# A change to a kernel

A Trainium2 kernel in raw Bass. Each change is traced through the code before it is run; then its result is given, and at the end why.

## The inputs

From the reference program:

~~~python
D_MODEL = 2048
BATCH = 1
SEQ = 256
DEPTH = 1
S5_WIDTH = D_MODEL // 2
S5_GROUP = 16
S5_GROUPS = S5_WIDTH // S5_GROUP
S5_STATE = 64
S5_DT_MIN = 0.001
S5_DT_MAX = 0.1
DN_HEADS = 8
DN_DK = 128
DN_DV = 128
DN_QK_WIDTH = DN_HEADS * DN_DK
DN_V_WIDTH = DN_HEADS * DN_DV
DN_CONV = 4
DN_CHUNK = 64
DN_DT_MIN = 0.001
DN_DT_MAX = 0.1
FFN_DIM = 5632
FFN_CONV = 3
NORM_EPS = 1e-6
OFF_U = S5_WIDTH
OFF_QKV = OFF_U + 2 * DN_QK_WIDTH + DN_V_WIDTH
OFF_Z = OFF_QKV + DN_V_WIDTH
OFF_BETA = OFF_Z + DN_HEADS
OFF_ALPHA = OFF_BETA + DN_HEADS
OFF_GS = OFF_ALPHA + D_MODEL
N_IN = OFF_GS + D_MODEL
SPLITS = [OFF_U, OFF_QKV, OFF_Z, OFF_BETA, OFF_ALPHA, OFF_GS]
GRID_W = 64
CTX_LEN = 256
D_MIX = D_MODEL
D_ATTN = D_MIX // 2
D_RWKV = D_MIX - D_ATTN
HEAD_DIM = 64
N_HEADS_A = D_ATTN // HEAD_DIM
N_KV_HEADS = 4
GQA_GROUP = N_HEADS_A // N_KV_HEADS
WINDOW = 128
BLOCK = 128
BAND = BLOCK + 2 * WINDOW
ROPE_BASE = 10000.0
RWKV_HEAD = 64
N_HEADS_R = D_RWKV // RWKV_HEAD
def setup_inputs(seed=0):
    out = dict(first_inputs(seed))
    for name, value in second_inputs(seed + 1).items():
        if name != "x":
            out[name + "_2"] = value
    return out
def setup_inputs(seed=0):
    import zlib
    import numpy as np
    out = dict(_drawn_inputs(seed))
    spreads = {}
    factors = {'mix_norm_w': 4.271,
     's5_log_dt': 38.352,
     's5_a_re': 64.0,
     's5_a_im': 38.128,
     's5_b_re': 52.584,
     's5_b_im': 54.912,
     's5_c_re': 53.32,
     's5_c_im': 53.736,
     'dn_norm_w': 8.0,
     'ffn_norm_w': 3.855,
     'final_norm_w': 2.742,
     'ada_b_2': 2.781,
     'norm1_g_2': 5.249,
     'norm2_g_2': 26.113,
     'attn_sink_2': 8.0,
     'w_up_2': 13.557,
     'k_k_2': 200.0,
     'k_a_2': 5.173,
     'lnx_g_2': 172.43,
     'lnx_b_2': 200.0,
     'w0_2': 3.664}
    for name, (base, spread) in spreads.items():
        noise = np.random.default_rng([zlib.crc32(name.encode()), seed]).standard_normal(out[name].shape)
        drawn = base * np.exp(spread * noise) if base else spread * noise
        out[name] = jnp.asarray(drawn.astype(out[name].dtype))
    for name, factor in factors.items():
        out[name] = (out[name] * factor).astype(out[name].dtype)
    return out
~~~

## The kernel

This version passes the check below. Parts that the changes do not touch are left out, as marked.

~~~python
import concourse.bass as bass
from concourse import mybir
from contextlib import ExitStack
import numpy as np
F32 = mybir.dt.float32
F32R = mybir.dt.float32r
U32 = mybir.dt.uint32
ALU = mybir.AluOpType
ACT = mybir.ActivationFunctionType
AX = mybir.AxisListType
ds = bass.ds
P = 128
T = 256
D = 2048
KD = D // P
# ... lines 16 to 20 left out
C = 64
# ... lines 22 to 30 left out
class Steps:
    def __init__(self, sem, names):
        self.sem, self.names, self.k = sem, names, 0
    def did(self, name):
        assert self.names[self.k % len(self.names)] == name, (self.names[self.k % len(self.names)], name)
        self.k += 1
        return self.sem
    def at(self, i, name):
        return self.sem, i * len(self.names) + (self.names.index(name) + 1)
    def before(self, i, bodies=1):
        return self.sem, i * (bodies * len(self.names))
PHASES = [("w_in", 18), ("glu", 4), ("dn_proj", 2), ("w_out", 4), ("ffn_up", 22), ("ffn_down", 12),
          ("w_in2", 10), ("w_out2", 4), ("ffn_up2", 22), ("ffn_down2", 12)]
ROUND0, _r = {}, 0
for _n, _c in PHASES:
    ROUND0[_n] = _r
# ... lines 47 to 50 left out
TURN0, _t = {}, 0
for _n, _c in PHASES:
    TURN0[_n] = _t
# ... lines 54 to 65 left out
def program(nc, d):
    ctx = ExitStack()
    with ctx:
        base = (nc.sbuf_base + 63) // 64 * 64
        def sb(name, shape, offset, dt=F32):
            return nc.alloc_sbuf_tensor_at(name, [P] + list(shape), dt, offset=base + int(offset * KB))
# ... lines 72 to 91 left out
        H0, A0, TMP = 87.75, 119.75, 191.75
# ... lines 93 to 166 left out
        hi_ready, lo_ready, used = sem("hi_ready"), sem("lo_ready"), sem("used")
# ... lines 168 to 179 left out
        sa = steps("split_act", "hi0 hi1 hi2 hi3")
        sv = steps("split_dve", "lo0 lo1 lo2 lo3")
# ... lines 182 to 186 left out
        def load_round(sp, src, rnd, n, first=False, chunks=range(4), ring=4):
# ... lines 188 to 206 left out
        def products(pe, rnd, k, tiles, bank, act_hi, act_lo, first, last, turn=None, split=None):
# ... lines 208 to 210 left out
            for n, (s, t) in enumerate(tiles):
                if split is not None and n % 4 == 0:
                    pe.wait_ge(*sv.at(split, f"lo{t // 4}"))
                hi = w_hi[:, k % 4, s * P:s * P + P]
                lo = w_lo[:, k % 4, s * P:s * P + P]
# ... lines 216 to 222 left out
        def wide_products(pe, rnd, k, tiles, bank, pair, first, last, turn=None, split=None):
            if turn is not None:
                pe.wait_ge(free[bank], turn)
            pe.wait_ge(lo_ready, rnd * 8 + k + 1)
            for n, (s, t) in enumerate(tiles):
                if split is not None and n % 4 == 0:
                    pe.wait_ge(*sv.at(split, f"lo{t // 4}"))
                hi = w_hi[:, k % 4, s * P:s * P + P]
                lo = w_lo[:, k % 4, s * P:s * P + P]
                pe.matmul(halves(bank), hi, pair[:, :, t, :], start=first and n == 0, stop=False)
                mm = pe.matmul(po[bank][:, 0:T], lo, pair[:, 0, t, :], start=False, stop=last and n == len(tiles) - 1)
            return mm
        def project_wide(pe, phase, rounds, pair, split=None, first=0):
            with pe.Fori(first, rounds) as i:
                rnd = i + ROUND0[phase]
                for k in range(8):
                    o, half = k // 2, k % 2
                    turn = i + TURN0[phase] if half == 0 else None
                    wide_products(pe, rnd, k, [(s, half * 8 + s) for s in range(8)], o, pair,
                                  half == 0, half == 1, turn, split if k < 2 else None).then_inc(used, 1)
# ... lines 243 to 254 left out
        def project_down(pe, phase, first=0, last=4, under=None, ready=None):
# ... lines 256 to 299 left out
        def scaled_dve(dve, q, w, out, r, x=x):
            for t in range(4 * q, 4 * q + 4):
                last = dve.scalar_tensor_tensor(out[:, t, :], x[:, t, :], w(t), r, ALU.mult, ALU.mult)
            last.then_inc(nb_v.did(HQ[q]), 1)
        def split_quarter_act(act, q, out_hi, n, shift=None, h=hf):
            act.wait_ge(*nb_v.at(n, HQ[q]))
            if shift is None:
                last = act.activation(out_hi[:, 4 * q:4 * q + 4, :], h[:, 4 * q:4 * q + 4, :], ACT.Copy)
            else:
                for t in range(4 * q, 4 * q + 4):
                    last = act.activation(out_hi[:, t, :], h[:, t, :], ACT.Identity, bias=shift(t))
            last.then_inc(sa.did(f"hi{q}"), 1)
        def split_quarter_dve(dve, m, q, out_lo, out_hi, shift=None, h=hf):
            s = slice(4 * q, 4 * q + 4)
            dve.wait_ge(*sa.at(m, f"hi{q}"))
            if shift is None:
                last = dve.tensor_tensor(out_lo[:, s, :], h[:, s, :], out_hi[:, s, :].bitcast(F32), ALU.subtract)
            else:
                for t in range(4 * q, 4 * q + 4):
                    last = dve.scalar_tensor_tensor(out_lo[:, t, :], h[:, t, :], shift(t),
# ... lines 320 to 327 left out
        def split_act(act, m, out_hi, n, shift=None):
            for q in range(4):
# ... lines 330 to 333 left out
                else:
                    for t in range(4 * q, 4 * q + 4):
                        last = act.activation(out_hi[:, t, :], hf[:, t, :], ACT.Identity, bias=shift(t))
# ... lines 337 to 426 left out
        def ada_dve(dve, b, out):
            dve.wait_ge(ada_cols, b + 1)
            m = out[:, 0:8].rearrange("p (n s) -> p n s", s=2)
            last = dve.tensor_tensor(mod[:, 4 * b:4 * b + 4], m[:, :, 0], pcol("ada_b", 4 * b, 4), ALU.add)
            if b < 8:
                last = dve.tensor_tensor(modc[:, 4 * b:4 * b + 4], m[:, :, 1], pcol("ada_b", 4 * b, 4), ALU.add)
# ... lines 433 to 463 left out
        def pieces(pe, phase, rounds, r_off, act_hi, act_lo, k_tiles, bank, guard):
            per = 8 if k_tiles == 8 else 4
            for i in range(rounds):
                rnd = ROUND0[phase] + r_off + i
                for k in range(8):
# ... lines 469 to 473 left out
                    for s in range(8):
                        t = half * 8 + s
                        hi, lo = (w[:, k % 4, s * P:s * P + P] for w in (w_hi, w_lo))
                        first, end = half == 0 and s == 0, (k_tiles == 8 or half == 1) and s == 7
# ... lines 478 to 803 left out
            dve.tensor_scalar(n_r[S], pa[0][S, 0:T], EPS, n_s[S, 0:1], ALU.add, ALU.mult).then_inc(unv.did("eps"), 1)
# ... lines 805 to 841 left out
        def rows_dve(dve, link):
# ... lines 843 to 858 left out
            for c in range(NCH):
                last = dve.tensor_tensor_scan(d_rows[H8, 0, c * C:c * C + C], ones[H8, 0:C],
# ... lines 861 to 907 left out
        def lower(ap, b, first=0):
# ... lines 909 to 911 left out
        def narrow(bank, first=0):
# ... lines 913 to 978 left out
        def yd(part, t, tiles=1):
# ... lines 980 to 987 left out
        def dn_act(act, i):
# ... lines 989 to 995 left out
            for a in range(2):
                for t in range(2):
                    m = a * 2 + t
                    last = act.activation(d_bv[:, m, :], pa[3][:, m * P:m * P + P], ACT.Copy,
# ... lines 1000 to 1040 left out
        def dn_dve(dve, i):
# ... lines 1042 to 1047 left out
            for a in range(2):
                for t in range(2):
                    m = 2 * a + t
                    last = dve.tensor_scalar(d_e1[:, m, :], pa[0][:, m * C:m * C + C],
                                             d_cols[:, t, 0, 2 * i + a:2 * i + a + 1], 0.0, ALU.subtract, ALU.min)
            last.then_inc(dnv.did("df"), 1)
# ... lines 1054 to 1063 left out
            for a in range(2):
                for t in range(2):
                    m = a * 2 + t
                    last = dve.tensor_scalar(d_kd[:, m, :], pa[3][:, m * P:m * P + P],
                                             d_cols[:, t, 2, 2 * i + a:2 * i + a + 1], None, ALU.mult)
            last.then_inc(dnv.did("kd"), 1)
# ... lines 1070 to 1073 left out
            dve.tensor_tensor(i_a[:], narrow(pa[0]), i_a[:], ALU.mult).then_inc(dnv.did("at"), 1)
# ... lines 1075 to 1081 left out
            for c in range(NCH):
# ... lines 1083 to 1086 left out
                dve.tensor_tensor(d_ur[r], bv, pa[0][r, 0:2 * P].rearrange("p (a n) -> p a n", a=2),
                                  ALU.subtract).then_inc(dnv.did(f"ur{c}"), 1)
# ... lines 1089 to 1092 left out
                for a in range(2):
                    last = dve.scalar_tensor_tensor(d_s[:, a, :], d_s[:, a, :], d_el[:, a, c:c + 1],
                                                    pa[3][:, a * P:a * P + P], ALU.mult, ALU.add)
                last.then_inc(dnv.did(f"st{c}"), 1)
# ... lines 1097 to 1174 left out
        def dn_glu_act(act):
            for i in range(4):
                dn = dn_act(act, i)
                for t in range(DN_TURNS):
# ... lines 1179 to 1181 left out
                    if t >= 6 and t % 6 == 0:
                        k = t // 3 - 1
                        act.wait_ge(used, glu_round(i) * 8 + k + 1)
                        if i or k > 1:
                            act.wait_ge(*glu_v.before(i * 4 + k // 2))
# ... lines 1187 to 1217 left out
        def dn_proj_pe(pe):
            def tiles(i, k, some):
                for t in some:
                    hi, lo = (w[:, k % 4, t * P:t * P + P] for w in (w_hi, w_lo))
# ... lines 1222 to 1225 left out
            def ready(i, k):
                pe.wait_ge(free[k % 4], i * 2 + (TURN0["dn_proj"] + k // 4))
                pe.wait_ge(lo_ready, (i + ROUND0["dn_proj"]) * 8 + k + 1)
# ... lines 1229 to 1233 left out
            for k in range(3):
                tiles(0, k, (6, 7)).then_inc(used, 1)
            for i in range(2):
                for k in range(0 if i else 3, 8):
                    ready(i, k)
                    tiles(i, k, range(8)).then_inc(used, 1)
        def w_out_first_pe(pe):
            def piece(k):
                o, half = k // 2, k % 2
                return wide_products(pe, ROUND0["w_out"], k, [(s, half * 8 + s) for s in range(8)], o, mg, half == 0, half == 1,
                                     TURN0["w_out"] if half == 0 else None)
            pe.wait_ge(mrg_lo, 8)
            piece(0).then_inc(used, 1)
            piece(2)
            pe.wait_ge(mrg_lo, 16)
            piece(1).then_inc(used, 2)
            for k in range(3, 8):
                piece(k).then_inc(used, 1)
# ... lines 1252 to 1260 left out
        zr = sb("zr", [8, T], H0)
        q = sb("q", [8, T], H0 + 8)
        ts0 = sb("ts0", [28], A0 + 78)
        AT = A0 + 78.25
# ... lines 1265 to 1273 left out
        t_s = [sb(f"t_s{e}", [4, T2], A0 + 8 * e) for e in range(2)]
        t_pt = [sb(f"t_pt{e}", [4, 4, P], A0 + 16 + 8 * e) for e in range(2)]
        def pair(name, shape, offset, size):
            return [sb(f"{name}{e}", shape, offset + e * size) for e in range(2)]
        R2, R3, R4, RAW = H0 + 16, A0 + 68, A0 + 78.25, 32
        k_s, k_a, k_kd = pair("k_s", [T], A0, 1), pair("k_a", [T], A0 + 2, 1), pair("k_kd", [T], A0 + 4, 1)
        k_cs, k_gi = pair("k_cs", [T], A0 + 6, 1), pair("k_gi", [T], A0 + 8, 1)
        k_nt = pair("k_nt", [4, C], A0 + 8, 1)
        k_bo = k_a[0]
        k_bh, k_kh = pair("k_bh", [T], A0 + 12, 1), pair("k_kh", [T], A0 + 14, 1)
        j_a = {x: pair(f"j_a_{x}", [4, C], A0 + 16 + 2 * n, 1) for n, x in enumerate("cl")}
        j_inv = {x: pair(f"j_inv_{x}", [4, C], A0 + 20 + 2 * n, 1) for n, x in enumerate("cl")}
        j_p, j_work = pair("j_p", [4, C], 76, 1), pair("j_work", [4, C], 78, 1)
        k_ah, k_g = pair("k_ah", [4, T], A0 + 24, 4), pair("k_g", [4, T], R2, 4)
# ... lines 1288 to 1297 left out
        k_rst, k_rows, k_gt = (sb(n, [T], R4 + o) for o, n in enumerate(("k_rst", "k_rows", "k_gt")))
        k_oka, k_pick = sb("k_oka", [8], R4 + 9.5), sb("k_pick", [P], A0 + 10)
        n_sqs = sb("n_sqs", [2, T2], H0 + 20)
        n_rows, n_sel = sb("n_rows", [T], H0 + 24), sb("n_sel", [64], H0 + 25)
        k_bv = sb("k_bv", [2, T], R4 + 3)
        k_y, k_ln = sb("k_y", [T], R4 + 5), sb("k_ln", [T], R4 + 6)
# ... lines 1304 to 1310 stand in the diff
        xc_in = sem("xc_in")
        att_in, rwk_in = sem("att_in"), sem("rwk_in")
        k_up_in, k_gate_in = sem("k_up_in"), sem("k_gate_in")
        rop = steps("rope_pe", "rot")
        rov = steps("rope_dve", "sin cos add")
        vtp, vta = sem("att_v_pe"), sem("att_v_act")
# ... lines 1317 to 1321 left out
        PERIOD = ("O C V C P O V C V O P C O V C O V P C V C O P V O C P O V C P V C P V C P V C P").split()
        def by_chunk(first, per_chunk, x):
# ... lines 1324 to 1327 left out
            return " ".join(first + out)
# ... lines 1329 to 1333 left out
        pre_v = {x: steps(f"pre_v_{x}", "cs0 cs1 an0 ah0 an1 ah1"
                          + lat(x, " rh0 rh1 bo0 bo2") + " im0 im1 nt0 nt1 " + lat(x, "ab0 ab1 ak0 ak1 ") + "kk"
                          + lat(x, " bv")) for x in "cl"}
        pre_g = {x: steps(f"pre_g_{x}", " ".join(f"kd{e} b0{e} b1{e} kh{e}" for e in range(2))) for x in "cl"}
# ... lines 1338 to 1345 left out
        po_p, po_a, po_v = steps("po_p", "mean gate var"), steps("po_a", "y0 gt sq sqrt"), \
            steps("po_v", "y1 yc eps rec n1 n2 out")
# ... lines 1348 to 1351 left out
        X, I, inv_bank = (pa[2], po[2]), (pa[0], po[0], pa[1], po[1]), (pa[3], po[3])
# ... lines 1353 to 1357 left out
        def project2(pe):
            def piece(rnd, k, o, half, wide, turn):
                tiles = [(s, half * 8 + s) for s in range(8)]
                if not wide:
                    return products(pe, rnd, k, tiles, o % 4, hx_hi, hx_lo, half == 0, half == 1, turn)
                if turn is not None:
                    pe.wait_ge(free[o % 4], turn)
                pe.wait_ge(lo_ready, rnd * 8 + k + 1)
                for n, (s, t) in enumerate(tiles):
                    hi, lo = (w[:, k % 4, s * P:s * P + P] for w in (w_hi, w_lo))
                    if o == 0 and n % 4 == 0:
                        pe.wait_ge(*sv.at(3, f"lo{t // 4}"))
                    for w, part in ((lo, 1), (hi, 0), (hi, 1)):
                        mm = pe.matmul(po[o % 4][:].rearrange("p (s t) -> p s t", s=2), w, hh[:, :, part, t, :],
                                       start=half == 0 and n == 0 and w is lo,
                                       stop=half == 1 and n == 7 and w is hi and part == 1)
                return mm
            under = under_q_pe(pe)
            for r in range(10):
                for k in range(8):
# ... lines 1378 to 1382 left out
                    piece(r + ROUND0["w_in2"], k, k // 2, k % 2, wide, turn).then_inc(used, 1)
                    if r >= 6:
                        next(under)
        def shifted(dve, out, src, n, wide, at, inc):
            if wide:
                out, src = (v.rearrange("p (s t) -> p s t", s=2) for v in (out, src))
# ... lines 1389 to 1392 left out
            dve.tensor_scalar(out, src, ts0[:, n], None, ALU.mult).then_inc(shift_sum, 1)
# ... lines 1394 to 1407 left out
        def under_q_pe(pe):
            for s in range(32):
# ... lines 1410 to 1419 left out
                if s in ROPE_AT:
# ... lines 1421 to 1423 left out
                    pe.wait_ge(*rov.before(n))
# ... lines 1425 to 1434 left out
        def under_q_act(act):
            for s in range(32):
                if s + 1 in NORM_AT:
                    j = NORM_AT[s + 1]
                    if j == 0:
                        act.wait_ge(used, (ROUND0["w_in2"] + 6) * 8)
# ... lines 1441 to 1454 left out
        def under_q_dve(dve):
            for s in range(32):
                if s == 4:
                    dve.wait_ge(used, (ROUND0["w_in2"] + 6) * 8)
# ... lines 1459 to 1476 left out
                    dve.tensor_tensor(tile, tile, t_rot[:], ALU.add).then_inc(rov.did("add"), 1)
# ... lines 1478 to 1532 left out
        def att_query_act(act, b, bank):
            act.wait_ge(*otp.at(b, "o"))
            act.activation(q[:, b, :], bank[:, 0:T], ACT.Copy).then_inc(ota.did("q"), 1)
        def att_act(act, b):
            for n in range(4):
# ... lines 1538 to 1540 left out
                act.activation(t_pt[b % 2][:, n], quarters(turn_bank(b, n)), ACT.Copy).then_inc(ata.did(f"t{n}"), 1)
# ... lines 1542 to 1545 left out
        def att_scores_dve(dve, b):
# ... lines 1547 to 1558 left out
            dve.tensor_tensor(st[3], sink, st[0], ALU.subtract).then_inc(asv.did("d"), 1)
# ... lines 1560 to 1573 left out
        def ffn_up_act(act, phase, f, round_act):
            def body(i, rnd, k):
# ... lines 1576 to 1580 left out
                if k % 4 == 3:
                    act.wait_ge(ff_prod, j + (KF * f + 1))
                    settle(act)
                    act.activation(f_hi[:, ds(j, 1), :], conv_v[:], ACT.Copy).then_inc(ff_hi, 1)
            round_act(act, phase, 22, body)
        def ffn_up_dve(dve, phase, f, round_dve, conv):
            def body(i, rnd, k):
# ... lines 1588 to 1590 left out
                if k % 4 == 1:
                    dve.wait_ge(used, rnd * 8 + k + 1)
# ... lines 1593 to 1602 left out
                if k % 4 == 3:
                    dve.wait_ge(used, rnd * 8 + k + 1)
# ... lines 1605 to 1615 left out
                    dve.tensor_tensor(f_lo[:, ds(j, 1), :], conv_v[:], f_hi[:, ds(j, 1), :].bitcast(F32),
                                      ALU.subtract).then_inc(ff_lo, 1)
# ... lines 1618 to 1638 left out
        def ffn_down_dve(dve, phase, final=False):
            def body(i, final):
                for q in range(24):
                    rnd = i * 3 + (ROUND0[phase] + q // 8)
                    if q % 6 == 5:
                        o = q // 6
                        xt = x[:, ds(i * 4 + o, 1), :].rearrange("p a t -> p (a t)")
                        dve.wait_ge(used, rnd * 8 + q % 8 + 1)
# ... lines 1647 to 1654 left out
        def half(a):
            return slice(64 * a, 64 * a + 64)
# ... lines 1657 to 1672 left out
                load(j, 2, k_gate_in)
            sp.wait_ge(*po_p.at(6, "gate"))
            load(7, 2, k_gate_in)
        def woven(**streams):
            for turn in PERIOD:
# ... lines 1678 to 1684 stand in the diff
                woven(C=chunk(eng, j, "l", q), V=inverse(eng, j + 1, "c"), P=prep(eng, j + 1, "l", 1 - q))
            woven(P=prep(eng, 0, "c", 0))
            woven(V=inverse(eng, 0, "c"), P=prep(eng, 0, "l", 0))
            tile(0, 0, False)
            with eng.Fori(0, 3) as i:
# ... lines 1690 to 1696 stand in the diff
        def inv_no(j, x):
            return j * 2 + (x == "l")
        def cols_of(x):
            return slice(off(x), off(x) + T)
        def two(bank, first=0):
            return bank[:, first:first + T].rearrange("p (n c) -> p n c", n=2)
        def first_unit(j, x):
            return isinstance(j, int) and j == 0 and x == "c"
        def prep_pe(pe, j, x, q):
            A, V, Q = pre_a[x], pre_v[x], pre_p[x]
            H, U = cols_of(x), slot(x, q)
            pe.wait_ge(k_up_in, j * 16 + 16)
            if x == "l":
                pe.wait_ge(*pre_v["c"].at(j, "kk"))
            elif not first_unit(j, x):
                pe.wait_ge(*pre_v["l"].at(j - 1, "kk"))
            settle(pe)
            for n, name in enumerate("sa"):
# ... lines 1715 to 1726 left out
            for e in range(2):
                pe.wait_ge(*pre_g[x].at(j, f"kh{e}"))
                if e:
                    pe.wait_ge(*A.at(j, "vt"))
                elif behind:
                    pe.wait_ge(*po_v.at(j - 2, "eps"))
                for m, src in enumerate((k_bh, k_kh)):
                    for n in range(2):
                        o = (2 * m + n) * P
                        mm = pe.transpose(I[3 - e][:, o:o + P], src[e][:, n * P:n * P + P], ident[:])
# ... lines 1737 to 1805 left out
        def prep_act(act, j, x, q):
# ... lines 1807 to 1811 left out
            for n, (out, col) in enumerate(((k_s, "w0"), (k_a, "a0"))):
                for e in range(2):
                    act.wait_ge(*Q.at(j, f"a{e}"))
                    settle(act)
                    act.activation(out[e][:], I[e][:, n * T:n * T + T], ACT.Sigmoid,
                                   bias=par[:, ds(j + (COL[col] + 8 * e), 1)]).then_inc(A.did(f"{'sa'[n]}{e}"), 1)
# ... lines 1818 to 1825 left out
            act.activation(k_vt[:, B], two(I[2]), ACT.Copy).then_inc(A.did("vt"), 1)
# ... lines 1827 to 1838 left out
            for e in range(2):
                act.wait_ge(*Q.at(j, f"nv{e}"))
                act.activation(k_nv[e][:, U], two(I[2 + e]), ACT.Copy).then_inc(A.did(f"nv{e}"), 1)
            yield
            yield
        def prep_pool(pool, j, x, q):
            A, G = pre_a[x], pre_g[x]
            H = cols_of(x)
            if x == "l":
                pool.wait_ge(*pre_v["c"].at(j, "kk"))
            elif not first_unit(j, x):
                pool.wait_ge(*pre_v["l"].at(j - 1, "kk"))
# ... lines 1851 to 1866 left out
        def prep_dve(dve, j, x, q):
            A, V, Q = pre_a[x], pre_v[x], pre_p[x]
            H, U = cols_of(x), slot(x, q)
            def signal(ins, name):
                ins.then_inc(V.did(name), 1)
# ... lines 1872 to 1890 left out
            if x == "l":
# ... lines 1892 to 1894 left out
                dve.wait_ge(*pre_g[x].at(j, "kh1"))
# ... lines 1896 to 1942 left out
        def inverse_act(act, j, x):
            yield
        def inverse_dve(dve, j, x):
            dve.wait_ge(*pre_v[x].at(j, "im1"))
# ... lines 1947 to 1953 left out
        def chunk_pe(pe, j, x, q):
            A, V, Q = ch_a[x], ch_v[x], ch_p[x]
            U = slot(x, q)
            for s in range(NCH):
                zero, end = x == "c" and s == 0, x == "l" and s == NCH - 1
                if s == 0:
# ... lines 1960 to 1963 left out
                    elif not isinstance(j, int) or j > 0:
                        pe.wait_ge(*po_v.at(j - 1, "y1"))
                if not zero:
                    for e in range(2):
                        c = order(e)[s]
                        if s:
                            pe.wait_ge(*V.at(j, f"sa{e}_0" if x == "c" and s == 1 else f"sb{e}_{s - 1}"))
# ... lines 1971 to 2008 left out
        def chunk_act(act, j, x, q):
            for s in range(NCH):
                for e in range(2):
                    if (x == "c" and s == 0) or (x == "l" and s == NCH - 1):
                        continue
                    last = order(e)[s] * C + (C - 1 if e == 0 else 0)
                    if s == 0:
                        act.wait_ge(*ch_v["c"].at(j, f"sb{e}_{NCH - 1}"))
                    else:
                        act.wait_ge(*ch_v[x].at(j, f"sa{e}_0" if x == "c" and s == 1 else f"sb{e}_{s - 1}"))
# ... lines 2019 to 2021 left out
                for e in range(2):
                    r = half(order(e)[s] % 2)
                    act.wait_ge(*ch_p[x].at(j, f"u{e}_{s}"))
                    act.activation(k_u[e][r], X[e][r, P:2 * P], ACT.Copy).then_inc(ch_a[x].did(f"u{e}_{s}"), 1)
                yield
                yield
        def chunk_dve(dve, j, x, q):
            V, Q = ch_v[x], ch_p[x]
            U = slot(x, q)
            for s in range(NCH):
# ... lines 2032 to 2042 left out
                for e in range(2):
# ... lines 2044 to 2046 left out
                    last = c * C + (C - 1 if e == 0 else 0)
                    g = k_g[e][:, U, last:last + 1]
                    dve.wait_ge(*Q.at(j, f"d{e}_{s}"))
                    if zero:
                        dve.tensor_scalar(k_S[e][:], X[e][:, 0:P], g, None, ALU.mult).then_inc(V.did(f"sa{e}_{s}"), 1)
# ... lines 2052 to 2056 left out
        def post_pe(pe, j, q):
            yield
            pe.wait_ge(*po_v.at(j, "y1"))
# ... lines 2060 to 2070 left out
        def post_act(act, j, q):
            act.wait_ge(*ch_p["l"].at(j, f"d0_{NCH - 1}"))
            act.activation(k_y[:], X[0][:, T:T2], ACT.Copy).then_inc(po_a.did("y0"), 1)
            yield
            act.wait_ge(*po_p.at(j, "gate"))
            act.activation(k_gt[:], I[2][:, 0:T], ACT.Copy).then_inc(po_a.did("gt"), 1)
            yield
            act.wait_ge(*po_v.at(j, "yc"))
# ... lines 2079 to 2081 left out
            act.wait_ge(*po_v.at(j, "eps"))
            act.activation(k_ln[:], k_ln[:], ACT.Sqrt).then_inc(po_a.did("sqrt"), 1)
            yield
        def post_dve(dve, j, q):
            def then(ins, name):
                ins.then_inc(po_v.did(name), 1)
                dve.wait_ge(*po_v.at(j, name))
# ... lines 2089 to 2092 left out
            dve.tensor_tensor(k_y[:], X[1][:, T:T2], k_y[:], ALU.add).then_inc(po_v.did("y1"), 1)
# ... lines 2094 to 2096 left out
            dve.wait_ge(*po_v.at(j, "y1"))
            dve.scalar_tensor_tensor(k_y[:], I[3][:, 0:T], -1.0 / 64, k_y[:], ALU.mult, ALU.add).then_inc(po_v.did("yc"), 1)
# ... lines 2099 to 2101 left out
            dve.tensor_scalar(k_ln[:], I[3][:, 0:T], 1.0 / 64, 64e-5, ALU.mult, ALU.add).then_inc(po_v.did("eps"), 1)
            yield
            dve.wait_ge(*po_a.at(j, "sqrt"))
            dve.reciprocal(k_ln[:], k_ln[:]).then_inc(po_v.did("rec"), 1)
            yield
            dve.wait_ge(*po_v.at(j, "rec"))
# ... lines 2108 to 2110 left out
            zr_j = zr[:, ds(j, 1), :].rearrange("p a t -> p (a t)")
            dve.wait_ge(*po_a.at(j, "gt"))
            dve.tensor_tensor(zr_j, k_gt[:], k_y[:], ALU.mult).then_inc(po_v.did("out"), 1)
            yield
        def first_keys_dve(dve):
            dve.wait_ge(rows_rec, 1)
            dve.tensor_copy(k_rows[0:32], n_rows[0:32]).then_inc(home, 1)
            dve.tensor_scalar(k_oka[:], pcol("k_a", 0, 8), -1.0, 1.0, ALU.mult, ALU.add).then_inc(home, 1)
            for e in range(2):
                dve.memset(X[e][:, 0:P], 0.0).then_inc(home, 1)
            dve.wait_ge(home, 5)
            dve.sem_inc(k0v.did("zero"), 1)
            dve.wait_ge(*k0p.at(0, "norm"))
# ... lines 2124 to 2133 stand in the diff
            sp.wait_ge(*ata.before(8))
            sp.wait_ge(*atp.before(8))
            rk_loads(sp)
            sp.wait_ge(*po_v.before(8))
        def ctx_shift(t):
# ... lines 2139 to 2141 left out
        def down_and_norms_act(act):
            for i in range(4):
                for q in range(24):
                    split_hi(act, i * 3 + (ROUND0["ffn_down"] + q // 8), q % 8 + LOOK, down_width(q + LOOK))
# ... lines 2146 to 2173 left out
        def down_and_norms_dve(dve, link):
# ... lines 2175 to 2180 left out
            for i in range(4):
                for q in range(24):
                    rnd = i * 3 + (ROUND0["ffn_down"] + q // 8)
                    if q % 6 == 5:
                        o = q // 6
                        n = i * 4 + o
                        dve.wait_ge(used, rnd * 8 + q % 8 + 1)
# ... lines 2188 to 2229 left out
            for t in range(KD):
                ins = dve.scalar_tensor_tensor(x[:, t, :], x[:, t, :], pcol("final_norm", t), rstd_c, ALU.mult, ALU.mult)
            ins.then_inc(x_rec, 1)
# ... lines 2233 to 2241 left out
        def block2_pool(pool):
            pool.wait_ge(used, 8 * ROUND0["w_out"])
            for n in range(4):
                late_load(pool, n)
            pool.wait_ge(used, 8 * ROUND0["ffn_down"])
# ... lines 2247 to 2249 left out
            pool.wait_ge(*sv.at(3, "lo3"))
# ... lines 2251 to 2254 left out
            pool.wait_ge(*ata.before(8))
            pool.wait_ge(*atp.before(8))
            for t, n in ((k_masks, "k_masks"), (k_bd, "k_bd"), (k_rst, "k_rst")):
                pool.dma_start(t[:], d[n]).then_inc(rwk_in, 16)
            phases(pool, prep_pool, idle, idle, idle)
            for n in range(196, 256):
                late_load(pool, n)
        def block2_act(act, round_act):
            def on_kv(i, rnd, k):
                if k % 2:
                    act.wait_ge(used, rnd * 8 + k + 1)
                    settle(act)
                    act.activation(kv[:, ds(k // 2, 1), :], po[k // 2][:], ACT.Copy).then_inc(free[k // 2], 1)
# ... lines 2268 to 2272 left out
            for r in range(6, 10):
                for k in range(8):
                    rnd = r + ROUND0["w_in2"]
                    split_hi(act, rnd, k + LOOK)
                    if r < 8 and k % 2:
                        act.wait_ge(used, rnd * 8 + k + 1)
                        act.activation(q[:, (r - 6) * 4 + k // 2, :], po[k // 2][:, 0:T], ACT.Copy).then_inc(free[k // 2], 1)
# ... lines 2280 to 2283 left out
            att_query_act(act, 7, turn_bank(8, 0))
            act.activation(zl[:, 0, :], zl[:, 0, :], ACT.Tanh).then_inc(low_a, 1)
            act.activation(zg[:, 0, :], zg[:, 0, :], ACT.Sigmoid).then_inc(low_a, 1)
            act.activation(zg[:, 1, :], zg[:, 1, :], ACT.Sigmoid).then_inc(low_a, 1)
            norm_pick(act, 0).then_inc(home, 1)
# ... lines 2289 to 2298 stand in the diff
                split_quarter_act(act, n, h_hi, 3, lambda t: mod[:, 48 + t:49 + t])
            ffn_up_act(act, "ffn_up2", 1, round_act)
            ffn_down_act(act, "ffn_down2", True)
            root_act(act, 4)
        def block2_dve(dve, round_dve, conv):
            def link(ins):
                ins.then_inc(dv, 1)
                cc[0] += 1
                dve.wait_ge(dv, cc[0])
            dve.wait_ge(*sv.at(3, "lo3"))
            link(dve.tensor_tensor(ts0[:], pcol("ts_prev", 0, 28), pcol("ts_next", 0, 28), ALU.add))
            link(dve.tensor_scalar(ts0[:], ts0[:], -1.0, 1.0, ALU.mult, ALU.add))
            def shift_round(dst, n0, base_n, at0, wide=True):
                def body(i, rnd, k):
                    if k % 2:
                        o = k // 2
                        dve.wait_ge(used, rnd * 8 + k + 1)
# ... lines 2316 to 2320 left out
            def low_round(i, rnd, k):
                if k % 2:
                    o = k // 2
                    dve.wait_ge(used, rnd * 8 + k + 1)
                    out = zl[:, o, :] if o < 2 else zg[:, o - 2, :]
                    n = 16 + o if o < 2 else 24 + o
                    shifted(dve, out, po[o][:, 0:T2 if o < 2 else T], slice(n, n + 1), o < 2, i * 8 + (32 + 2 * o), free[o])
# ... lines 2328 to 2331 left out
            for r in range(6):
                for k in range(8):
                    rnd = r + ROUND0["w_in2"]
# ... lines 2335 to 2345 left out
            for r in range(6, 10):
                for k in range(8):
                    rnd = r + ROUND0["w_in2"]
                    if r >= 8 and k % 2:
                        o, n = k // 2, (r - 8) * 4 + k // 2
                        dve.wait_ge(used, rnd * 8 + k + 1)
                        shifted(dve, zr[:, n, :], po[o][:, 0:T], slice(18 + n, 19 + n), False, 40 + 2 * n, free[o])
# ... lines 2353 to 2357 left out
            all_freed(dve, "w_out2")
            late_dve(dve, 3, 9, pa[3])
            att_scores_dve(dve, 0)
            att_scores_dve(dve, 1)
            for b in range(8):
                att_sum_dve(dve, b)
                if b < 6:
                    att_scores_dve(dve, b + 2)
                att_scale_dve(dve, b)
# ... lines 2367 to 2378 stand in the diff
                    xt = x[:, ds(i * 4 + o, 1), :].rearrange("p a t -> p (a t)")
                    dve.wait_ge(used, rnd * 8 + k + 1)
                    add_gated_halves(dve, xt, o, mod[:, ds(i * 4 + (32 + o), 1)], "w_out2", i)
                    sum_dve(dve, i, o, 2)
            dve.wait_ge(late_read, 4)
            mix_scales(dve, link, 0, mod[:, 64:80], "norm2")
            sum_start_dve(dve)
            round_dve(dve, "w_out2", 4, on_out)
# ... lines 2387 to 2390 left out
            late_dve(dve, 12, 4, pa[3])
            dve.wait_ge(late_read, 5)
            dve.wait_ge(ff_lo, 2 * KF)
            sum_start_dve(dve)
            ffn_down_dve(dve, "ffn_down2", True)
# ... lines 2396 to 2401 stand in the diff
            all_freed(pe, "w_out2")
            pe.wait_ge(*rov.before(10))
            pe.wait_ge(vta, 2)
            pe.wait_ge(late_read, 4)
            att_scores_pe(pe, 0)
# ... lines 2407 to 2410 left out
            att_turn_pe(pe, 7, turn_bank(8, 0))
            pe.wait_ge(*ota.at(7, "q"))
            pe.wait_ge(low_a, 3)
            pe.wait_ge(rwk_in, 48)
            pe.wait_ge(*k0v.at(0, "zero"))
# ... lines 2416 to 2422 stand in the diff
                if n < 4:
                    late_columns(pe, 12 + n, pa[3][:, 8 * n:8 * n + 8])
            project_down(pe, "ffn_down2", 0, 1, ready=2 * KF)
            project_down(pe, "ffn_down2", 1, 4)
            sum_pe(pe, 3)
# ... lines 2428 to 2432 left out
        def load_phase(sp, phase, name, rounds, first=False, between=None, after=None):
            if first:
                load_round(sp, chunk_rows(name), 0, 0, first=True)
            elif between is not None:
                load_round(sp, chunk_rows(name), ROUND0[phase], 0, chunks=(0, 1))
                between(sp)
                load_round(sp, chunk_rows(name), ROUND0[phase], 0, chunks=(2, 3))
            elif after is not None:
                load_round(sp, chunk_rows(name), ROUND0[phase], 0, chunks=(0, 1), ring=after)
                sp.wait_ge(ada_used, 4 * ADA_S5)
                load_round(sp, chunk_rows(name), ROUND0[phase], 0, chunks=(2, 3))
            with sp.Fori(1 if first or between is not None or after is not None else 0, rounds) as i:
                load_round(sp, chunk_rows(name), i + ROUND0[phase], i * 4)
        def load_gates_and_ada(sp):
            w_in = chunk_rows("w_in")
            for n in range(S5_N + 2):
                if n < S5_N:
                    load_round(sp, w_in, ROUND0["w_in"] + 10 + n // 4, (10 + n // 4) * 4,
                               chunks=(n % 4,), ring=4 if n < 2 else 2)
                if n == 2:
                    sp.wait_ge(hi_ready, (ROUND0["w_in"] + 10) * 8)
                    sp.wait_ge(lo_ready, (ROUND0["w_in"] + 10) * 8)
# ... lines 2455 to 2457 left out
        def load_glu(sp):
            for n in range(16):
                load_round(sp, chunk_rows("glu"), ROUND0["glu"] + n // 4, n // 4 * 4, chunks=(n % 4,), ring=2)
        def load_down(sp, phase, name):
            src = down_rows(name)
            with sp.Fori(0, 4) as i:
                for q in range(12):
# ... lines 2465 to 2469 left out
                    sp.dma_start(raw[:, c, 0:w], src(i * 4 + o, s, w)).then_inc(landed[c], 16)
# ... lines 2471 to 2487 left out
        def _(pool):
            s5_pool(pool)
            pool.wait_ge(used, 144)
            pool.dma_start(d_masks[:], d["k_masks"]).then_inc(mask_in, 16)
            pool.wait_ge(used, 8 * ROUND0["dn_proj"])
# ... lines 2493 to 2495 left out
        def _(act):
# ... lines 2497 to 2517 left out
            for r in range(2):
                for k in range(8):
                    split_hi(act, r, k + LOOK)
                    if k % 2:
                        act.wait_ge(used, r * 8 + k + 1)
                        act.activation(u[:, r * 4 + k // 2, :], evacuate(k // 2), ACT.Copy).then_inc(free[k // 2], 1)
# ... lines 2524 to 2535 left out
            for r in (8, 9):
                for k in range(8):
                    split_hi(act, r, k + LOOK)
                    if k % 2:
                        act.wait_ge(used, r * 8 + k + 1)
# ... lines 2541 to 2544 left out
            for h in range(2):
                act.activation(ys_hi[:, 4 * h:4 * h + 4, :], u[:, 4 * h:4 * h + 4, :], ACT.Copy).then_inc(branch_done, 1)
# ... lines 2547 to 2549 left out
            def on_merge(i, rnd, k):
# ... lines 2551 to 2553 left out
                act.activation(m_hi[:, o, :], gates[:, o, :], ACT.Copy).then_inc(mrg_a, 1)
# ... lines 2555 to 2563 left out
        def _(dve):
            def link(ins):
                ins.then_inc(dv, 1)
# ... lines 2567 to 2588 left out
            for q in range(5):
                if q < 4:
                    for t in range(4 * q, 4 * q + 4):
                        last = dve.scalar_tensor_tensor(hf[:, t, :], x[:, t, :], pcol("mix_norm", t), rstd[:],
                                                        ALU.mult, ALU.mult)
                    last.then_inc(nv.did(HQ[q]), 1)
# ... lines 2595 to 2602 left out
            def conv(dve, out, src, w, taps, at):
                ins = dve.tensor_scalar(out, src[:, 0:T], w(taps - 1), None, ALU.mult)
                for n, j in enumerate(range(taps - 2, -1, -1)):
                    s = taps - 1 - j
                    ins.then_inc(conv_sum, 1)
                    dve.wait_ge(conv_sum, at + (n + 1))
                    ins = dve.scalar_tensor_tensor(out[:, s:T], src[:, 0:T - s], w(j), out[:, s:T],
                                                   ALU.mult, ALU.add)
                return ins
            def on_qkv(i, rnd, k):
                if k % 2:
                    o = k // 2
                    dve.wait_ge(used, rnd * 8 + k + 1)
# ... lines 2616 to 2618 left out
            dve.wait_ge(*sv.at(0, "lo3"))
# ... lines 2620 to 2631 left out
            dve.wait_ge(used, 144)
            dve.tensor_copy(d_hot[H8], ident[H8, 0:8].unsqueeze(2).broadcast_to([HEADS, 8, P])).then_inc(dn_wide, 1)
            for h in range(2):
                dve.wait_ge(branch_done, h + 1)
                dve.tensor_tensor(ys_lo[:, 4 * h:4 * h + 4, :], u[:, 4 * h:4 * h + 4, :],
                                  ys_hi[:, 4 * h:4 * h + 4, :].bitcast(F32), ALU.subtract).then_inc(branch_lo, 1)
# ... lines 2638 to 2641 left out
            def on_merge(i, rnd, k):
                n = i * 8 + k
                dve.wait_ge(used, rnd * 8 + k + 1)
                dve.wait_ge(*mrg_v.before(n))
# ... lines 2646 to 2655 left out
            def on_out(i, rnd, k):
                if k % 2:
                    o = k // 2
                    xt = x[:, ds(i * 4 + o, 1), :].rearrange("p a t -> p (a t)")
                    dve.wait_ge(used, rnd * 8 + k + 1)
# ... lines 2661 to 2670 left out
        def _(pe):
# ... lines 2672 to 2679 left out
            def w_in_rounds(rounds, stream):
                for r in rounds:
                    for k in range(8):
                        o, half = k // 2, k % 2
                        products(pe, r, k, [(s, half * 8 + s) for s in range(8)], o, h_hi, h_lo, half == 0, half == 1,
                                 r + TURN0["w_in"] if half == 0 else None, 0 if r == 0 and k < 2 else None).then_inc(used, 1)
# ... lines 2686 to 2737 left out
def constants():
# ... lines 2739 to 2745 left out
    before = same & (t[:, None] < t[None, :])
# ... lines 2747 to 2829 left out
    out["w_out2"] = tiles(np.concatenate([w_out[q_cols], w_out[1024:]], 0))
# ... lines 2831 to 2880 left out
~~~

## The check

Each version is built for the chip and then run in the instruction-level simulator with its race detector on. The run must end, and the outputs must be finite and agree with the reference within bounds. A version can fail by a data race, a semaphore race, a deadlock, NaN or inf, wrong values, a read of memory that it has not written, or a refusal by the build. The simulator fills memory that was never written with NaN and refuses most reads of bytes that still belong to an earlier tile. The race detector takes semaphore waits and drains, with what follows from them, as order. Queue order serves between TensorE's matmuls and transposes, except in the row-tile case below; on another engine it does not order a compute instruction's write after an earlier compute instruction's read, whatever the distance. It also counts as data races, when nothing orders them, two engines on one PSUM bank and 32-partition quadrant, reads included; two matmuls from different row tiles of one tiling mode into one bank and quadrant; and two Pool instructions in which different Q7 cores both read or both write the same 16 partitions, the cores being counted from each operand's start partition. A wait on an engine's compute instruction covers its earlier compute instructions. Most reads of SBUF or PSUM bytes last written under another tensor's name are refused, padding included.

## Change 1, to the kernel above

~~~diff
--- before.py
+++ after.py
@@ -1304,7 +1304,7 @@
         k_kk = sb("k_kk", [T2], R4 + 7)
         k_u = [sb("k_u0", [P], R3 + 7.25), sb("k_u1", [P], R4 + 9)]
         k_S, k_ur = pair("k_S", [P], 84.5, 0.5), pair("k_ur", [P], 85.5, 0.5)
-        om = sb("om", [2, KD, T], A0, F32R)
+        om = sb("om", [2, KD, T], A0 + 32, F32R)
         o_hi, o_lo = om[:, 0], om[:, 1]
         def order(e):
             return range(NCH) if e == 0 else range(NCH - 1, -1, -1)
@@ -1678,7 +1678,7 @@
                 stream = streams.get(turn)
                 if stream is not None:
                     next(stream, None)
-        def phases(eng, prep, inverse, chunk, post):
+        def phases(eng, prep, inverse, chunk, post, split=None):
             def tile(j, q, behind=True):
                 woven(C=chunk(eng, j, "c", q), V=inverse(eng, j, "l"), P=prep(eng, j + 1, "c", 1 - q),
                       O=post(eng, j - 1, 1 - q) if behind else None)
@@ -1690,7 +1690,7 @@
                 tile(i * 2 + 1, 1)
                 tile(i * 2 + 2, 0)
             woven(C=chunk(eng, 7, "c", 1), V=inverse(eng, 7, "l"), O=post(eng, 6, 0))
-            woven(C=chunk(eng, 7, "l", 1))
+            woven(C=chunk(eng, 7, "l", 1), O=split(eng) if split is not None else None)
             woven(O=post(eng, 7, 1))
         def slot(x, q):
             return 2 * q + (x == "l")
@@ -2124,10 +2124,38 @@
             dve.scalar_tensor_tensor(k_kk[:, 0:T], zk[:, 0, 0:T], pcol("k_k"), pa[1][:, 0:T], ALU.mult, ALU.mult)\
                .then_inc(k0v.did("kk"), 1)
             dve.wait_ge(*k0v.at(0, "kk"))
+        O_PARTS = ((0, 4, None), (4, 4, 0), (8, 4, 1), (12, 2, 2), (14, 2, 3))
+        def o_src(t, n):
+            return q[:, t:t + n, :] if t < 8 else zr[:, t - 8:t - 8 + n, :]
+        def o_hi_act(act, t, n, name):
+            ins = act.activation(o_hi[:, t:t + n, :], o_src(t, n), ACT.Copy)
+            if name is not None:
+                ins.then_inc(sa.did(f"hi{name}"), 1)
+        def o_lo_dve(dve, t, n, name):
+            if name is not None:
+                dve.wait_ge(*sa.at(4, f"hi{name}"))
+            else:
+                dve.wait_ge(*sa.at(4, "hi0"))
+            ins = dve.tensor_tensor(o_lo[:, t:t + n, :], o_src(t, n), o_hi[:, t:t + n, :].bitcast(F32), ALU.subtract)
+            if name is not None:
+                ins.then_inc(sv.did(f"lo{name}"), 1)
+        def o_split_act(act):
+            act.wait_ge(*pre_v["l"].before(8))
+            act.wait_ge(*pre_g["l"].before(8))
+            act.wait_ge(*po_v.before(6))
+            for part in O_PARTS[:4]:
+                o_hi_act(act, *part)
+                yield
+        def o_split_dve(dve):
+            yield
+            yield
+            for part in O_PARTS[:4]:
+                o_lo_dve(dve, *part)
+                yield
         def rk_act(act):
-            phases(act, prep_act, inverse_act, chunk_act, post_act)
+            phases(act, prep_act, inverse_act, chunk_act, post_act, o_split_act)
         def rk_dve(dve):
-            phases(dve, prep_dve, inverse_dve, chunk_dve, post_dve)
+            phases(dve, prep_dve, inverse_dve, chunk_dve, post_dve, o_split_dve)
         def rk_pe(pe):
             phases(pe, prep_pe, inverse_pe, chunk_pe, post_pe)
         def load_recurrence(sp):
@@ -2289,10 +2317,7 @@
             act.wait_ge(home, 5)
             rk_act(act)
             act.wait_ge(*po_v.before(8))
-            for n, src in enumerate((q, zr)):
-                for m in range(2):
-                    s = slice(8 * n + 4 * m, 8 * n + 4 * m + 4)
-                    act.activation(o_hi[:, s, :], src[:, 4 * m:4 * m + 4, :], ACT.Copy).then_inc(sa.did(f"hi{2 * n + m}"), 1)
+            o_hi_act(act, *O_PARTS[4])
             round_act(act, "w_out2", 4, lambda i, rnd, k: sum_act(act, "w_out2", i, k // 2, 2) if k % 2 else None)
             root_act(act, 3)
             for n in range(4):
@@ -2367,12 +2392,7 @@
             dve.wait_ge(rwk_in, 48)
             first_keys_dve(dve)
             rk_dve(dve)
-            for n, src in enumerate((q, zr)):
-                for m in range(2):
-                    s = slice(8 * n + 4 * m, 8 * n + 4 * m + 4)
-                    dve.wait_ge(*sa.at(4, f"hi{2 * n + m}"))
-                    dve.tensor_tensor(o_lo[:, s, :], src[:, 4 * m:4 * m + 4, :], o_hi[:, s, :].bitcast(F32), ALU.subtract)\
-                       .then_inc(sv.did(f"lo{2 * n + m}"), 1)
+            o_lo_dve(dve, *O_PARTS[4])
             def on_out(i, rnd, k):
                 if k % 2:
                     o = k // 2
@@ -2396,6 +2416,20 @@
             root_dve(dve, 4)
             for n in range(4):
                 scaled_dve(dve, n, lambda t: pcol("final2", t), x, rstd[:])
+        def w_out2_first_pe(pe):
+            def piece(k, some=range(8), first=True, last=True):
+                o, half = k // 2, k % 2
+                return wide_products(pe, ROUND0["w_out2"], k, [(s, half * 8 + s) for s in some], o, om,
+                                     half == 0 and first, half == 1 and last, TURN0["w_out2"] if half == 0 else None)
+            pe.wait_ge(*sv.at(4, "lo0"))
+            piece(0).then_inc(used, 1)
+            piece(2)
+            pe.wait_ge(*sv.at(4, "lo2"))
+            piece(1, range(6), last=False)
+            pe.wait_ge(*sv.at(4, "lo3"))
+            piece(1, (6, 7), first=False).then_inc(used, 2)
+            for k in range(3, 8):
+                piece(k).then_inc(used, 1)
         def block2_pe(pe):
             pe.wait_ge(*sv.at(2, "lo3"))
             project2(pe)
@@ -2416,7 +2450,8 @@
             pe.matmul(pa[1][:, 0:T], k_pick[0:32], k_rows[0:32], start=True, stop=True).then_inc(k0p.did("norm"), 1)
             pe.wait_ge(*k0v.at(0, "kk"))
             rk_pe(pe)
-            project_wide(pe, "w_out2", 4, om, split=4)
+            w_out2_first_pe(pe)
+            project_wide(pe, "w_out2", 4, om, first=1)
             sum_pe(pe, 2)
             for n in range(5):
                 project_wide(pe, "ffn_up2", (6, 11, 16, 21, 22)[n], h_pair, split=5, first=(0, 6, 11, 16, 21)[n])
~~~

### Trace

1. Hunks in order.
 - `om` moves from `A0` to `A0 + 32`. It is [2, 16, 256] F32R, 32 KiB per partition, so it now covers A0+32 to A0+64.
 - `phases` gains `split`, woven as stream O beside `chunk(eng, 7, "l", 1)`.
 - `O_PARTS`, `o_src`, `o_hi_act`, `o_lo_dve` and two generators are added. They touch `q`, `zr`, `om`, `sa` and `sv` (turn 4).
 - `rk_act` and `rk_dve` pass the generators.
 - The ACT and DVE split loops after the recurrence shrink to part 4.
 - `w_out2_first_pe` is new: round 0 of w_out2 in the order 0, 2, 1, 3 to 7, into `po[0..3]`. `project_wide` then starts at 1 and loses `split=4`.

2. Does the new place of `om` hit live bytes? The printed names end or begin outside it: `k_ah` is a pair of 4 KiB at A0+24, ending at A0+32. R3 is A0+68 and R4 is A0+78.25. `q` and `zr` sit at H0 to H0+16, which ends well below A0 = H0+32. The definitions at 1252-1260 are left out, so buffers between A0+32 and A0+64 cannot be named. Nothing printed overlaps; this place stays open and carries no verdict.

3. Are the source tiles ready when read? Parts 0 and 1 read `q` 0 to 7, parts 2 and 3 read `zr` 0 to 3 and 4 to 5, part 4 reads `zr` 6 to 7. `post_dve` writes `zr` at index j with "out", the last name of `po_v`. `act.wait_ge(*po_v.before(6))` means j = 0 to 5 are complete, which is tiles 0 to 5. Part 4 comes after `act.wait_ge(*po_v.before(8))`. `q` was written by ACT in `att_query_act`, before `home` and the recurrence; the PE and DVE work since then hangs on later ACT steps. `po_v` at 6 turns also follows from them. DVE reads of `zr` come after `sa.at(4, ...)`, hence after ACT's waits. Sources are ordered.

4. Do the step names run in order? `sa` is "hi0 hi1 hi2 hi3". Part 0 has name None and gives no increment; part 1 gives hi0, part 2 hi1, part 3 hi2, part 4 hi3. `did` asserts hold on ACT. On DVE part 0 waits for hi0, which is ACT's part 1, later on the same engine than part 0's write, so it covers it. `sv` follows as lo0 to lo3. Values at turn 4 are 17, 18, 19 and 20. The names agree with one engine each.

5. Can the generators stall the weave? ACT's waits are for prep of j = 7 ("l" of `pre_v` and `pre_g`, eight turns) and for post of j = 5. Prep of tile 7 "l" runs in `tile(6, 0)`'s second weave, and post 5 in its first; both are issued ahead of the last chunk on every engine. DVE's waits on `sa` hi0 need only those. No printed cycle appears. `o_split_act` has four trips and `next(stream, None)` stops on exhaustion; PERIOD has ten O letters, so all four parts are issued, DVE's two leading yields included.

6. Tile indices in `w_out2_first_pe`. Piece 0 (half 0) reads `om` tiles 0 to 7 after lo0, which covers parts 0 and 1. Piece 2 is also half 0, bank `po[1]`, tiles 0 to 7. Piece 1 on `range(6)` reads 8 to 13 after lo2 (parts 2 and 3); tiles 14 and 15 follow lo3. Data of `om` is therefore ready for each matmul.

7. Accumulation and counts. Piece 0 starts bank `po[0]` with start at n == 0. Piece 1 continues it: `half == 0 and first` is false both times, and stop falls only on the second part. Piece 2 starts `po[1]` in a different bank, so its clearing of has_written bits does not reach `po[0]`; the Trainium skill's PSUM page gives the zero region as one bank. `used` gets 1, 2, then five times 1, total 8, as the round needs; the 2 comes after pieces 2 and 1 are both issued.

8. Now the banks. The removed `split=4` made the PE wait on lo0 of turn 4, whose hi came after `act.wait_ge(*po_v.before(8))`. So formerly the first w_out2 matmul was behind all of post 7. What orders it now? lo0 (17) is issued by DVE inside the weave of chunk 7 "l", before `woven(O=post(eng, 7, 1))`. So lo0 says nothing of post 7.

9. Which banks does post 7 still read? `I = (pa[0], po[0], pa[1], po[1])`, so `I[3]` is `po[1]`. `post_dve` has `scalar_tensor_tensor(k_y[:], I[3][:, 0:T], ...)` for "yc", and then `dve.tensor_scalar(k_ln[:], I[3][:, 0:T], 1.0 / 64, 64e-5, ...)` for "eps". The second reads the result of PE's "var" step in `post_pe`. PE's last steps for j = 7 are mean, gate and var.

10. After var, PE's queue goes to `w_out2_first_pe`. It waits for `sv.at(4, "lo0")`, already met in the preceding weave. Piece 0 waits `free[0]` at `TURN0["w_out2"]` and `lo_ready`, and writes `po[0]` = `I[1]`, whose printed readers are in prep; that is covered by post and prep waits. Piece 2 waits `free[1]` at the same turn and `lo_ready` for k = 2, then writes `po[1]` with start.

11. Does either wait cover "eps" of j = 7? `free[1]` at that turn was counted by the w_in2 evacuations; block2_pe calls `all_freed(pe, "w_out2")` before attention, so it is long met. `lo_ready` could help if k = 2 weights were loaded after `sp.wait_ge(*po_v.before(8))` in `load_recurrence`. But `load_phase` loads `chunks=(0, 1)` ahead of `between(sp)`, and the splits run LOOK ahead (`split_hi(act, rnd, k + LOOK)` in w_in2's last round). With four chunks and eight k per round, chunks 0 and 1 are k = 0 to 3. The call of `load_phase` for w_out2 and LOOK's value are left out, yet the order 0, 2, 1 before lo3 only pays if these are early.

12. Could `post_pe` itself end by waiting for eps? Lines 2060-2070 are left out. Elsewhere the reuse of `I[3]` is guarded at the consumer: `prep_pe` has `pe.wait_ge(*po_v.at(j - 2, "eps"))` before transposing into `I[3 - e]`. That wait would be needless if `post_pe` closed with one. The new consumer of the bank has no such line.

13. Is "eps" covered later? `sv.at(4, "lo3")` comes after `rk_dve`, so it covers eps, but it stands behind `piece(2)` in the PE queue. `po_v` is waited nowhere in `w_out2_first_pe`. So PE's write of `po[1]` and DVE's read of `po[1]`, all partitions, are unordered. The sixteen matmuls of piece 0 give some distance in time only. The PSUM page of the Trainium skill says two engines on one bank and quadrant must be guarded by semaphore, reads included.

14. Remaining banks: `po[2]` and `po[3]` are first written by pieces 4 and 6, behind lo3, so X and the inverse banks are covered. Weighing up: the open place is `om`'s bytes beside the left-out buffers, which would also show as a race. The printed fault is the missing order between `tensor_scalar(k_ln, I[3] ...)` of j = 7 and `piece(2)`. The forecast is a data race on bank `po[1]`.

Verdict before the run: it fails with a data race (chance of passing: 14 in 100).

### Result

The version failed with a data race.

~~~text
PsumBankConflict: PSUM bank conflict (core 0): DVE READ(po1) and the earlier PE WRITE(po1) both use PSUM bank 1, partitions 0-31, and nothing orders them: the earlier instruction is PE instruction #17660 and engine DVE is only synchronized with PE instructions through #17642.
Prior Instruction I-27110 :  PE Matmult out=[dt.float32@po1_set:[[512, 128], [1, 256]]] in=[dt.float32r@om_220_set:[[8192, 128], [1, 256]], dt.float32r@w_lo_52_set+2048:[[4096, 128], [1, 128]]] start_tensor_calc=False stop_tensor_calc=False tile_size=(128, 128) tile_position=(0, 0) 
Current Instruction I-11880 : DVE TensorScalarPtr wait:S[po_p]>=24 out=[dt.float32@k_ln_212_set:[[256, 128], [1, 256]]] in=[dt.float32@po1_set:[[512, 128], [1, 256]], 0.015625, 0.00064] op0=AluOpType.mult reverse0=False op1=AluOpType.add reverse1=False apply_transpose=False is_tensor_scalar_addr=False is_scalar_tensor_tensor=False is_tensor_tensor_scan=False negate_second_output=False  update:S[po_v]++1
~~~

## Trying a fix

Steps 9 to 13 found this. In the message, `po1` is `I[3]`; DVE's `S[po_p]>=24` is "var" of j = 7, so this is its "eps" read; PE #17660 is a `piece(2)` product. PE needs `po_v.at(7, "eps")`, count 52, before `piece(2)`.

~~~diff
--- before.py
+++ after.py
@@ -2424,4 +2424,5 @@
             pe.wait_ge(*sv.at(4, "lo0"))
             piece(0).then_inc(used, 1)
+            pe.wait_ge(*po_v.at(7, "eps"))
             piece(2)
             pe.wait_ge(*sv.at(4, "lo2"))
~~~

The wait puts the "eps" read, and the earlier "yc" read, before every write of `po[1]` in this round. DVE's "eps" needs only "var", already ahead in PE's queue, so no cycle arises. `piece(0)` stays in front, and banks 2 and 3 follow lo3. A second fault could lie in left-out weight loads or in later bytes of `om`; the run got past the weave that first writes `om`, which favours a pass. Chance of passing: 88 in 100.

The patched version passed the check.

The pass confirms the order "eps" before `piece(2)`; the patched version was not run on a chip. The patch cures the fault. It gives up `piece(2)` running ahead of "eps"; `piece(1, range(6))`, which writes only `po[0]`, waits behind it too, and issuing that first is untested. Forecast: "needs only "var"" is too narrow: "yc", earlier in DVE's queue, waits for "y1", which reads ACT's "y0". The conclusion of no cycle holds: `post_pe` already has PE wait for "y1", and the patched run ended.

## Why change 1 failed

Two engines must not use one PSUM bank and 32-partition quadrant without an order between them, reads included; the message reports such a pair, and the Trainium skill's PSUM page gives the rule. Here the order must put the PE write after the read, because `piece(2)` overwrites what "eps" reads. Before the change, lo0 of turn 4 needed hi0, which ACT issued after `po_v.before(8)`, so `split=4` held PE behind all of post 7.

On a chip, an overlap raises `PSUM_COLLISION`, and a late read gets product sums in place of the variance; how often is not run.

The trace in hindsight. Steps 8 to 13 decided it: lo0 precedes post 7, and `piece(2)` reuses the bank that "eps" reads. Step 5 is wrong in "PERIOD has ten O letters"; the string holds eight. DVE's generator needs six turns for its two bare yields and four parts, so all are still issued. Its "need only those" is too narrow as well: ACT issues hi0 behind `chunk_act` steps of the same weave, so DVE's wait needs those too; the patched run ended, so no deadlock comes of it.

Steps 11 and 12 rested on left-out lines: early weights, and no closing wait in `post_pe`. The message settles both for this pair, since the write came before the read unordered. Step 2's open doubt about `om` at its new place is settled for the checker by the patched version, which keeps that place.

To carry over. When a split moves ahead of the last stage and its semaphore releases the consumer, list what the old, later wait also covered. Each PSUM bank that the consumer writes must still be ordered after the other engines' earlier uses of it, by a wait on the last of them or by another wait that implies it, as lo3 does here for banks 2 and 3.
